# A change to a kernel

A Trainium2 kernel in raw Bass. Each change is traced through the code before it is run; then its result is given, and at the end why.

## The inputs

From the reference program:

~~~python
D_MODEL = 1024
BATCH = 1
SEQ = 512
DEPTH = 2
F32 = jnp.float32
N_BRANCH = 4
ROPE_THETA = 500000.0
NORM_EPS = 1e-6
Q_BLOCK = 128
NEG_INF = -1e30
GDN_HEADS = 4
GDN_DK = 64
GDN_DV = 64
GDN_CONV = 4
GDN_CHUNK = 64
MLA_HEADS = 4
MLA_Q_LORA = 256
MLA_KV_LORA = 128
MLA_NOPE = 64
MLA_ROPE = 32
MLA_DV = 64
RWKV_HEADS = 4
RWKV_DH = 64
RWKV_DECAY_LORA = 64
RWKV_AAA_LORA = 64
RWKV_GATE_LORA = 128
RWKV_GN_EPS = 64e-5
DSA_HEADS = 4
DSA_DH = 64
IDX_HEADS = 8
IDX_DH = 64
IDX_TOPK_MAX = 256
D_FF = 4 * D_MODEL
GDN_QKV = 2 * GDN_HEADS * GDN_DK + GDN_HEADS * GDN_DV
GDN_SPLITS = (GDN_QKV, GDN_HEADS, GDN_HEADS, GDN_HEADS * GDN_DV)
MLA_SPLITS = (MLA_Q_LORA, MLA_KV_LORA, MLA_ROPE)
RWKV_W = RWKV_HEADS * RWKV_DH
RWKV_SPLITS = (RWKV_W, RWKV_W, RWKV_W, RWKV_DECAY_LORA, RWKV_AAA_LORA, RWKV_GATE_LORA)
DSA_W = DSA_HEADS * DSA_DH
DSA_SPLITS = (IDX_HEADS * IDX_DH, IDX_DH, IDX_HEADS, DSA_W, DSA_W, DSA_W)
GATE_SPLITS = (D_MODEL,) * N_BRANCH
~~~

The reference program's inputs, by name, type and shape:

~~~text
x: float32 [1, 512, 1024]
positions: int32 [1, 512]
mix_norm_g: float32 [2, 1024]
w_in: float32 [2, 1024, 7920]
gdn_conv_w: float32 [2, 4, 768]
gdn_a_log: float32 [2, 4]
gdn_dt_bias: float32 [2, 4]
gdn_norm_g: float32 [2, 64]
mla_q_norm_g: float32 [2, 256]
mla_kv_norm_g: float32 [2, 128]
mla_w_uq: float32 [2, 256, 384]
mla_w_ukv: float32 [2, 128, 512]
rwkv_mu: float32 [2, 1024]
rwkv_w0: float32 [2, 256]
rwkv_w_w2: float32 [2, 64, 256]
rwkv_a0: float32 [2, 256]
rwkv_w_a2: float32 [2, 64, 256]
rwkv_w_g2: float32 [2, 128, 256]
rwkv_k_k: float32 [2, 256]
rwkv_k_a: float32 [2, 256]
rwkv_r_k: float32 [2, 4, 64]
rwkv_ln_w: float32 [2, 256]
rwkv_ln_b: float32 [2, 256]
w_out_gdn: float32 [2, 256, 1024]
w_out_mla: float32 [2, 256, 1024]
w_out_rwkv: float32 [2, 256, 1024]
w_out_dsa: float32 [2, 256, 1024]
w_o: float32 [2, 1024, 1024]
mlp_norm_g: float32 [2, 1024]
w_up: float32 [2, 1024, 4096]
w_down: float32 [2, 4096, 1024]
final_norm_g: float32 [1024]
~~~

## The kernel

This version passes the check below. Parts that the changes do not touch are left out, as marked.

~~~python
from contextlib import ExitStack
import numpy as np
import concourse.bass as bass
from concourse import mybir
ALU = mybir.AluOpType
ACT = mybir.ActivationFunctionType
F32 = mybir.dt.float32
F32R = mybir.dt.float32r
I32 = mybir.dt.int32
AX_X = mybir.AxisListType.X
P = 128
T = 512
D = 1024
L = 2
KT = D // P
TT = T // P
C = 64
NC = T // C
H = 4
# ... lines 20 to 37 left out
QUARTERS = 4
def unit_list():
    u = [("rw", i) for i in range(8)] + [("misc", i) for i in range(2)]
    u += [("gd", i) for i in range(6)] + [("merge", 2, 0)]
# ... lines 42 to 52 stand in the diff
            u += [("up", 8 * q + i) for i in range(8)]
        if q >= 1:
            u += [("down", q - 1, i) for i in range(8)]
    return u
UNITS = unit_list()
NU = len(UNITS)
GATE_STEPS = tuple(range(1, 13))
# ... lines 60 to 109 left out
    at, cols = 0, []
# ... lines 111 to 126 left out
def build(nc, x_in, pos_in, wstream, par_in, const_in, tabs, x_dram, out):
    ctx = ExitStack()
    with ctx:
# ... lines 130 to 133 left out
        h_hi = sb("h_hi", [P, KT, T], F32R)
        h_lo = sb("h_lo", [P, KT, T], F32R)
# ... lines 136 to 148 left out
        ab = sb("ab", [P, TT, 16])
# ... lines 150 to 154 left out
        with nc.sbuf_tensor("arena", [P, AQ * T], F32) as arena:
            pass
        parts = sb("parts", [P, 4, KT, T], F32R)
        def ar(q, shape, at=0):
            n = int(np.prod(shape))
            v = arena[:, q * T + at:q * T + at + n]
            if len(shape) == 1:
                return v
            names = " ".join("abcd"[:len(shape)])
            return v.rearrange(f"p ({names}) -> p {names}", **{k: s for k, s in zip("abcd", shape)})
        xT = ar(AQ - KT, (KT, T))
        def cst(name):
            a, w = CONST[name]
            return consts[:, a:a + w]
# ... lines 169 to 174 left out
        S, per, before, key = {}, {}, {}, {}
# ... lines 176 to 185 left out
        a_full = sem("a_full")
# ... lines 187 to 199 left out
        tab_m_here = sem("tab_m_here")
        out_done = sem("out_done")
        dve_step = sem("dve_step")
# ... lines 203 to 228 left out
        def at(l, name, k):
            return l * per[key[name]] + before[name] + k
# ... lines 231 to 236 left out
            def next(self, pool, done, value=None):
                i = self.used[pool] % len(self.pools[pool])
                self.used[pool] += 1
                sem_, emptied = self.reader[pool][i]
                if value is None:
                    self.counts[key[done]] = self.counts.get(key[done], 0) + 1
                    value = self.counts[key[done]]
                self.reader[pool][i] = (S[done], value)
                return self.pools[pool][i], sem_, emptied
# ... lines 246 to 248 left out
            def next(self):
                self.n += 1
                return self.n
            def bank(self):
                return self.banks[(self.n - 1) % len(self.banks)]
        def of_parity(view, hp):
            return view.rearrange("p (k x) c -> p k x c", x=2)[:, :, hp, :]
        def quarter(i):
            return slice(i * C, (i + 1) * C)
# ... lines 258 to 270 left out
        G = dict(
            g_of=gsm[:, 4, :].unsqueeze(2).to_broadcast([P, M, C]),
            ci=mg[:, 0:6, :], zi=mg[:, 4:6, :], co=ar(31, (6, T)), z=ar(13, (2, T)), sig=ar(37, (6, T)), sq=ar(0, (4, T)), rs=ar(37, (4, T)),
            egc=ar(15, (2, T)), ers=ar(17, (2, T)), beta=ar(19, (2, T)), kb=ar(0, (2, T)), rt=ar(2, (2, T)), et=ar(4, (2, T)),
            bh=ar(21, (2, T)), vb=ar(23, (2, T)), d=ar(7, (M, C)), u=ar(37, (M, C)), arb=ar(39, (M, C)),
            e_tok=ar(15, (TT, 256)), v_tok=ar(19, (TT, 256)), b_tok=ar(17, (TT, 256)),
            x=ar(25, (M, C)), y=ar(27, (M, C)), t=ar(29, (M, C)),
            wt=ar(0, (2, T)), up=ar(4, (TT, 256)), o=ar(7, (2, T)), sq2=ar(9, (2, T)),
            g_wide=ar(41, (M * C,)), b_wide=ar(43, (M * C,)),
# ... lines 280 to 293 stand in the diff
        mg_hi, mg_lo = parts[:, 0], parts[:, 1]
        up_hi = [parts[:, 0], parts[:, 2]]
        up_lo = [parts[:, 1], parts[:, 3]]
        relu = ar(32, (2, T))
        relu2 = ar(34, (2, T))
        squares = [ar(8, (2, T)), ar(16, (2, T))]
# ... lines 300 to 302 left out
        POS = dict(i=ar(20, (T,)).bitcast(I32), f=ar(21, (T,)), ang=ar(22, (T,)), k=ar(23, (T,)), sin=ar(24, (2, T)), cos=ar(26, (2, T)),
# ... lines 304 to 306 left out
        def _(sp):
            sp.dma_start(consts[:, 0:2 * P], const_in[:, 0:2 * P]).then_inc(const_here, 16)
            for half in range(2):
                cols = slice(half * D // 2, (half + 1) * D // 2)
                sp.dma_start(xin[:, :, cols], x_in.rearrange("(t p) d -> p t d", p=P)[:, :, cols]).then_inc(x_here[half], 16)
            sp.dma_start(consts[:, 2 * P:], const_in[:, 2 * P:]).then_inc(more_here, 16)
            sp.dma_start(POS["i"], pos_in.partition_broadcast(P)).then_inc(pos_here, 16)
            for g in range(L * NU):
                l, u = divmod(g, NU)
                if g >= RING:
                    sp.wait_ge(S["split_lo"], g - RING + 1)
                sp.dma_start(ring[:, g % RING, :, :], wstream[g, :, 0:KT * P].rearrange("p (k n) -> p k n", n=P)).then_inc(w_here[g % RING], 16)
                if UNITS[u][0] == "merge":
                    n = merges_to(g)
                    if n >= OUT_RING:
                        sp.wait_ge(S["mg_done"], n - OUT_RING + 1)
                    sp.dma_start(out_ring[:, n % OUT_RING, :, :], wstream[g, :, KT * P:].rearrange("p (k n) -> p k n", n=P)).then_inc(out_here[n % OUT_RING], 16)
                if UNITS[u] == ("rw", 4):
                    if l == 0:
                        sp.wait_ge(S["x_t"], 8)
# ... lines 327 to 334 stand in the diff
                cols = slice(half * D // 2, (half + 1) * D // 2)
                sp.wait_ge(S["o_tok"], TT * (half + 1))
                sp.dma_start(out.rearrange("(t p) d -> p t d", p=P)[:, :, cols], xout[:, :, cols]).then_inc(out_done, 16)
            sp.wait_ge(out_done, 32)
        @block.gpsimd
        def _(pool):
            pool.dma_start(par[:], par_in[0]).then_inc(par_here, 16)
            for g in range(L * NU):
                l, u = divmod(g, NU)
                pool.wait_ge(S["split_hi"], g + 1)
                for half in range(2):
                    ks = slice(4 * half, 4 * half + 4)
                    raw = ring[:, g % RING, ks, :]
                    ins = nc.gpsimd.tensor_tensor(w_lo[:, g % SPLIT, ks, :], raw, w_hi[:, g % SPLIT, ks, :].bitcast(F32), ALU.subtract)
                ins.then_inc(S["split_lo"], 1)
                if g == 3:
                    for i in range(2):
                        pool.wait_ge(S["tab"], i + 1)
                        pool.dma_start(tabs[i, 0], POS["cos"][:, i, :]).then_inc(tab_out, 16)
                        pool.dma_start(tabs[i, 1], POS["sin"][:, i, :]).then_inc(tab_out, 16)
                if UNITS[u] == ("ds", 0):
# ... lines 356 to 363 stand in the diff
                    pool.dma_start(par[:], par_in[l + 1]).then_inc(par_here, 16)
        @block.tensor
        def _(pe):
# ... lines 367 to 386 left out
            def feat_group(want, l, hi, lo, pool, done, sem_name=None, k0=0):
                g = begin_unit(want, l)
                b, reader, emptied = banks.next(pool, done)
                pe.wait_ge(reader, emptied)
                split_product(g, b, hi, lo, sem_name, k0).then_inc(a_full if pool == "a" else v_full, 1)
            def mean_square(l):
# ... lines 393 to 395 left out
                mm(b[:], cst("ones"), sums[1], start=True, stop=True).then_inc(v_full, 1)
# ... lines 397 to 409 left out
            def gate(l, br, m):
                g = begin_unit(("merge", br, m), l)
                b, reader, emptied = banks.next("a", "mg_sig")
                pe.wait_ge(reader, emptied)
                split_product(g, b, h_hi, h_lo).then_inc(a_full, 1)
                return merges_to(g)
            def gates(l, br, i):
                return [gate(l, br, 2 * i), gate(l, br, 2 * i + 1)]
            def merge(l, br, slot, i, output=None):
                numbers = gates(l, br, i)
                if output:
                    pe.wait_ge(S[output], at(l, output, per[output]))
                merge_outputs(slot, numbers)
            def merge_outputs(slot, numbers):
                for j in range(2):
                    b, reader, emptied = banks.next("v", "mg_done")
                    pe.wait_ge(reader, emptied)
                    n = numbers[j]
                    pe.wait_ge(out_here[n % OUT_RING], 16 * (n // OUT_RING + 1))
                    for k in range(2):
                        ins = mm(b[:], out_ring[:, n % OUT_RING, k, :], yo[:, slot, k, :], start=k == 0, stop=k == 1)
                    ins.then_inc(v_full, 1)
# ... lines 432 to 449 left out
            def gate_pieces(l, br, i, numbers):
                for j in range(2):
                    g = begin_unit(("merge", br, 2 * i + j), l)
                    numbers.append(merges_to(g))
                    b, reader, emptied = banks.next("f", "mg_raw")
                    banks.counts["mg_sig"] += 1
                    pe.wait_ge(reader, emptied)
                    for k in range(KT):
                        mm(b[:], w_hi[:, g % SPLIT, k, :], h_hi[:, k, :], start=k == 0, stop=False)
                        mm(b[:], w_hi[:, g % SPLIT, k, :], h_lo[:, k, :], start=False, stop=False)
                        if k % 2 == 1:
                            yield
                    pe.wait_ge(S["split_lo"], g + 1)
                    for k in range(KT):
                        ins = mm(b[:], w_lo[:, g % SPLIT, k, :], h_hi[:, k, :], start=False, stop=k == KT - 1)
                        if k == 3:
                            yield
                    ins.then_inc(f_full, 1)
                    yield
# ... lines 469 to 479 left out
            def pair_matrices(lhs, rhs, x):
                b0, reader, emptied = banks.next("v", x + "_mat")
                pe.wait_ge(reader, emptied)
                b1, reader, emptied = banks.next("v", x + "_mat")
# ... lines 484 to 520 left out
            def through(l, x, V, rhs):
                pe.wait_ge(S[x + "_x"], at(l, x + "_x", 2 * len(LEVELS)))
                b0, reader, emptied = banks.next("a", x + "_wt")
                pe.wait_ge(reader, emptied)
                b1, reader, emptied = banks.next("a", x + "_wt")
# ... lines 526 to 577 left out
            def attention(l, x, q_of, k_of, fill):
                V = Dv if x == "d" else Mv
                steps = [(qt, h) for qt in range(TT) for h in range(H)]
                for i in range(len(steps) + 3):
                    if i < len(steps) and i % 2 == 0:
                        qt, h = steps[i]
                        n = (qt + 1) * P
                        b0, reader, emptied = banks.next("v", x + "_ss")
                        pe.wait_ge(reader, emptied)
                        b1, reader, emptied = banks.next("v", x + "_ss")
# ... lines 588 to 597 left out
                            ins = nc.tensor.transpose(b[:, k * P:(k + 1) * P], V["ss"][:, j % 4, k * P:(k + 1) * P], cst("ident"))
# ... lines 599 to 612 left out
            def output_transposes(l, x, qt):
                V = Dv if x == "d" else Mv
                pe.wait_ge(S[x + "_o"], at(l, x + "_o", 4 * qt + 4))
                b, reader, emptied = banks.next("a", x + "_y")
                pe.wait_ge(reader, emptied)
                for f in range(2):
                    ins = nc.tensor.transpose(b[:, f * P:(f + 1) * P], V["y"][:, qt % 2, f * P:(f + 1) * P], cst("ident"))
                ins.then_inc(a_full, 1)
# ... lines 621 to 628 left out
            for l in range(L):
# ... lines 630 to 670 left out
                numbers = [gate(l, 2, 0)]
# ... lines 672 to 679 left out
                pieces = unit_pieces(l, [("gd", 6), ("gd", 7)], "g_z")
# ... lines 681 to 684 left out
                more = [gate(l, 2, 2)]
# ... lines 686 to 702 left out
                mm(b[:, 0:M], cst("upto"), gsm[:, 4, :], start=True, stop=True).then_inc(v_full, 1)
# ... lines 704 to 706 left out
                numbers = [gate(l, 2, 6)]
# ... lines 708 to 711 left out
                numbers.append(gate(l, 2, 7))
                merge_outputs(0, numbers)
                invert(l, "g", G, lambda n: None)
                pe.wait_ge(S["g_tok"], at(l, "g_tok", 6))
# ... lines 716 to 734 stand in the diff
                    if i == 3:
                        for nm in ("dup", "dup_rot"):
                            b, reader, emptied = banks.next("v", "d_ik")
                            pe.wait_ge(reader, emptied)
                            mm(b[:], cst(nm), misc[:, 1, :], start=True, stop=True).then_inc(v_full, 1)
                    for j in () if i == 2 else (0, 1) if i == 3 else (i - 2,):
                        src = Dv["iq"][:, j, :] if j < 4 else Dv["q"][:, j - 4, :] if j < 6 else Dv["k"][:, j - 6, :]
                        b, reader, emptied = banks.next("v", "d_rot")
# ... lines 743 to 748 stand in the diff
                    pe.wait_ge(reader, emptied)
                    for t2 in range(2):
                        for f in range(2):
# ... lines 752 to 776 stand in the diff
                for k in range(2):
                    ins = mm(b[:], cst("ones"), Mv["sq"][:, k, :], start=k == 0, stop=k == 1)
                ins.then_inc(a_full, 1)
# ... lines 780 to 786 stand in the diff
                    pe.wait_ge(reader, emptied)
                    for k in range(2):
                        ins = mm(b[0:96, :], pr("uq")[:, k * 384 + h * 96:k * 384 + (h + 1) * 96], Mv["cq"][:, k, :], start=k == 0, stop=k == 1)
                    ins.then_inc(a_full, 1)
                for h in range(H):
# ... lines 792 to 804 left out
                mm(b[0:96, :], cst("rot_m")[64:96, 0:96], misc[64:96, 1, :], start=True, stop=True).then_inc(v_full, 1)
                for h in range(H):
                    b, reader, emptied = banks.next("v", "m_rot")
# ... lines 808 to 814 stand in the diff
                pe.wait_ge(S["m_v"], at(l, "m_v", 2))
                numbers = []
                pieces = gate_pieces(l, 1, 0, numbers)
                attention(l, "m", lambda h, qt: Mv["q"][0:96, h, qt * P:(qt + 1) * P],
                          lambda h, n: Mv["k"][0:96, h, 0:n], lambda i: next(pieces) if i in GATE_STEPS else None)
                more = [gate(l, 1, 2)]
# ... lines 821 to 830 stand in the diff
                    else:
                        feat_group(("wo", i), l, mg_hi, mg_lo, "v", "wo_done")
                for q in range(QUARTERS + 1):
# ... lines 834 to 858 left out
        def _(act):
# ... lines 860 to 901 left out
            def merge_sig(l, count=2):
                for _ in range(count):
                    act.wait_ge(a_full, filled.next())
                    b = filled.bank()
                    n = sigs[0]
                    if n >= GATES:
                        act.wait_ge(S["mg_done"], n - GATES + 1)
                    act_fn(sg[:, n % GATES, :], b[:], ACT.Sigmoid).then_inc(S["mg_sig"], 1)
                    sigs[0] += 1
                    split_next()
            def piecewise_sig(l, i):
                if i in (GATE_STEPS[5], GATE_STEPS[11]):
                    act.wait_ge(f_full, filled_f.next())
                    n = sigs[0] + (i == GATE_STEPS[11])
                    if n >= GATES:
                        act.wait_ge(S["mg_done"], n - GATES + 1)
                    act_fn(sg[:, n % GATES, :], filled_f.bank()[:], ACT.Copy).then_inc(S["mg_raw"], 1)
                    split_next()
            def late_sig(l, n):
                act.wait_ge(S["mg_raw"], at(l, "mg_raw", n))
                for _ in range(2):
                    n = sigs[0]
                    act_fn(sg[:, n % GATES, :], sg[:, n % GATES, :], ACT.Sigmoid).then_inc(S["mg_sig"], 1)
                    sigs[0] += 1
            units = [0]
            def split_next():
                g = units[0]
                if g < L * NU:
                    act.wait_ge(w_here[g % RING], 16 * (g // RING + 1))
                    act_fn(w_hi[:, g % SPLIT, :, :], ring[:, g % RING, :, :],
                           ACT.Copy).then_inc(S["split_hi"], 1)
                    units[0] += 1
# ... lines 934 to 944 left out
            def attention(l, x, V, slot, fill):
                steps = [(qt, h) for qt in range(TT) for h in range(H)]
                for i in range(len(steps) + 3):
                    if i < len(steps):
                        qt, h = steps[i]
                        n = (qt + 1) * P
                        act.wait_ge(S[x + "_ss"], at(l, x + "_ss", i + 1))
                        act_fn(V["ss"][:, i % 4, 0:n], V["ss"][:, i % 4, 0:n], ACT.Exp, scale=-1.0, bias=att[:, 0, i % 4:i % 4 + 1],
                               accum_out=att[:, 1, i % 4:i % 4 + 1]).then_inc(S[x + "_p"], 1)
                    if 2 <= i < len(steps) + 2:
                        j = i - 2
                        qt, h = steps[j]
                        act.wait_ge(a_full, filled.next())
                        b = filled.bank()
                        if j >= 3:
                            act.wait_ge(S[x + "_o"], at(l, x + "_o", j - 2))
                        act_fn(V["pt"][:, j % 3, 0:qt + 1, :], b[:, 0:(qt + 1) * P].rearrange("p (k n) -> p k n", n=P), ACT.Copy).then_inc(S[x + "_pt"], 1)
                    if i in OUTPUT_STEPS:
                        take_output(x, slot, OUTPUT_STEPS.index(i))
                    fill(i)
            def take_output(x, slot, qt):
                act.wait_ge(a_full, filled.next())
                b = filled.bank()
                act_fn(yo[:, slot, :, qt * P:(qt + 1) * P], b[:, 0:2 * P].rearrange("p (f n) -> p f n", n=P), ACT.Copy).then_inc(S[x + "_y"], 1)
# ... lines 969 to 981 left out
            for l in range(L):
# ... lines 983 to 1055 left out
                def conv_sigmoid(c):
                    if c in (3, 7):
                        act.wait_ge(f_full, filled_f.next())
                        act.wait_ge(S["g_conv"], at(l, "g_conv", 6))
                        act_fn(G["zi"][:, c // 4, :], filled_f.bank()[:], ACT.Copy).then_inc(S["g_z"], 1)
# ... lines 1061 to 1072 left out
                for i in range(6):
# ... lines 1074 to 1076 left out
                    dst = (G["egc"], G["ers"], G["beta"])[i // 2][:, f, :]
                    act_fn(dst, b[:], ACT.Exp if i < 4 else ACT.Copy).then_inc(S["g_feat"], 1)
# ... lines 1079 to 1086 left out
                merge_sig(l, 1)
                invert(l, "g", G, lambda n: None)
                after_inverse(l, "g", G)
                def take_first(c):
                    if c in (3, 7):
                        act.wait_ge(f_full, filled_f.next())
# ... lines 1093 to 1148 stand in the diff
                    act_fn(Mv["k"][0:64, h, :], b[0:64, :], ACT.Copy).then_inc(S["m_k"], 1)
                for half in range(2):
                    act.wait_ge(a_full, filled.next())
# ... lines 1152 to 1161 stand in the diff
                    if i > 1:
                        merge_sig(l)
                    for m in range(mg_tile, mg_tile + 2):
                        act.wait_ge(S["mg_done"], at(l, "mg_done", 24 + m + 1))
                        act_fn(mg_hi[:, m, :], mg[:, m, :], ACT.Copy).then_inc(S["mg_hi"], 1)
                    mg_tile += 2
                act.wait_ge(x_back, 16 * (l + 1))
                for m in range(8):
                    act.wait_ge(S["wo_done"], at(l, "wo_done", m + 1))
                    act_fn(h_hi[:, m, :], xT[:, m, :], ACT.Copy, scale=pr("mlp_g", m)).then_inc(S["n_hi"], 1)
                    split_next()
                    square(l, 1, m)
                for q in range(QUARTERS + 1):
                    if q < QUARTERS:
                        for i in range(8):
# ... lines 1177 to 1181 left out
                            act_fn(relu[:, n % 2, :], b[:], ACT.Relu).then_inc(S["up_relu"], 1)
# ... lines 1183 to 1192 left out
            for half in range(2):
                for t in range(TT):
                    act.wait_ge(a_full, filled.next())
                    b = filled.bank()
                    act_fn(xout[:, t, half * T:(half + 1) * T], b[:], ACT.Copy).then_inc(S["o_tok"], 1)
        @block.vector
        def _(dve):
# ... lines 1200 to 1202 left out
            def reached(name):
                name = key.get(name, name)
                counts[name] = counts.get(name, 0) + 1
                return counts[name]
            def link(ins):
                ins.then_inc(dve_step, 1)
                dve.wait_ge(dve_step, reached("step"))
            def tt(out_, a, b, op):
                link(v.tensor_tensor(out_, a, b, op))
# ... lines 1212 to 1215 left out
            MUL, ADD, SUB = ALU.mult, ALU.add, ALU.subtract
# ... lines 1217 to 1222 left out
            def norm(l, gain, parts=True):
# ... lines 1224 to 1231 left out
                for k in range(KT + 1):
                    if k < KT:
                        ins = v.scalar_tensor_tensor(mg[:, k, :], xT[:, k, :], pr(gain, k), b[:], MUL, MUL)
# ... lines 1235 to 1280 left out
            def scan(l, x, V, fill):
# ... lines 1282 to 1284 left out
                for c in range(NC):
# ... lines 1286 to 1293 left out
                    for h in range(H):
                        f, hp = divmod(h, 2)
                        hr = slice(hp * C, (hp + 1) * C)
                        ins = v.scalar_tensor_tensor(out=s_z[hr, f, hp, :], in0=s_z[hr, f, hp, :], scalar=pc[hr, f, c:c + 1],
# ... lines 1298 to 1302 left out
            def merge(l, first=False):
                for _ in range(2):
                    n = merged[0]
                    m = n % 8
                    dve.wait_ge(v_full, filled.next())
                    b = filled.bank()
                    dve.wait_ge(S["mg_sig"], n + 1)
                    s = sg[:, n % GATES, :]
                    if first:
                        v.tensor_tensor(mg[:, m, :], b[:], s, MUL).then_inc(S["mg_done"], 1)
                        dve.wait_ge(S["mg_done"], reached("mg_done"))
                    else:
                        tt(s, b[:], s, MUL)
                        v.tensor_tensor(mg[:, m, :], mg[:, m, :], s, ADD).then_inc(S["mg_done"], 1)
                        dve.wait_ge(S["mg_done"], reached("mg_done"))
                    merged[0] += 1
            def attention(l, x, V, scale, bias):
                steps = [(qt, h) for qt in range(TT) for h in range(H)]
                scores = {}
# ... lines 1322 to 1332 left out
                        v.tensor_tensor_reduce(V["ss"][:, i % 4, 0:n], b[:, 0:n], bias(qt), -scale, 3e38, ADD, ALU.min,
                                               att[:, 0, i % 4:i % 4 + 1]).then_inc(S[x + "_ss"], 1)
# ... lines 1335 to 1359 left out
            for l in range(L):
                dve.wait_ge(par_here, 16 * (l + 1))
                norm(l, "mix_g")
                if l == 0:
# ... lines 1364 to 1376 left out
                    for i in range(2):
                        dve.wait_ge(S["tab_sin"], i + 1)
                        cos = POS["cos"][:, i, :]
                        tt(cos, cos, cos, MUL)
                        v.tensor_scalar(cos, cos, -2.0, 1.0, MUL, ADD).then_inc(S["tab"], 1)
# ... lines 1382 to 1398 left out
                v.tensor_tensor(R["tmp"], R["kk"], R["kk"], MUL).then_inc(S["r_sq"], 1)
# ... lines 1400 to 1419 left out
                    v.scalar_tensor_tensor(R["tmp"][:, f, :], k_[:, f, :], pr("r_k", f), r_[:, f, :], MUL, MUL).then_inc(S["r_bsq"], 1)
# ... lines 1421 to 1478 left out
                v.tensor_tensor(R["sq"], R["o"], R["o"], MUL).then_inc(S["r_sq2"], 1)
# ... lines 1480 to 1483 left out
                v.tensor_tensor(G["sq"], G["co"][:, 0:4, :], G["co"][:, 0:4, :], MUL).then_inc(S["g_sq"], 1)
# ... lines 1485 to 1513 left out
                v.tensor_tensor(G["co"][:, 2:4, :], G["co"][:, 2:4, :], G["rs"][:, 2:4, :], MUL).then_inc(S["g_qk"], 1)
# ... lines 1515 to 1540 left out
                cos, sin = Dv["tab"][:, 0, :], Dv["tab"][:, 1, :]
                dve.wait_ge(v_full, filled.next())
                b = filled.bank()
                v.tensor_tensor(Dv["ik"], b[:], cos, MUL).then_inc(S["d_ik"], 1)
                dve.wait_ge(S["d_ik"], reached("d_ik"))
                dve.wait_ge(v_full, filled.next())
                b = filled.bank()
# ... lines 1548 to 1586 stand in the diff
                    tt(Dv["tmp"], b[:], sin, MUL)
# ... lines 1588 to 1617 stand in the diff
                dve.wait_ge(S["m_krb"], reached("m_krb"))
                tt(Mv["kr"][rp, :], misc[rp, 1, :], cos, MUL)
                for h in range(H):
                    v.tensor_tensor(Mv["k"][rp, h, :], Mv["kr"][rp, :], Mv["tmp"][rp, :], ADD).then_inc(S["m_kr"], 1)
                    dve.wait_ge(S["m_kr"], reached("m_kr"))
                for h in range(H):
                    dve.wait_ge(v_full, filled.next())
                    b = filled.bank()
                    tt(Mv["tmp"][rp, :], b[rp, :], sin, MUL)
                    x_ = Mv["q"][rp, h, :]
                    tt(x_, x_, cos, MUL)
                    v.tensor_tensor(x_, x_, Mv["tmp"][rp, :], ADD).then_inc(S["m_rot"], 1)
# ... lines 1630 to 1635 stand in the diff
                    if i >= 1:
                        for m in range(2 * i - 2, 2 * i):
                            dve.wait_ge(S["mg_hi"], at(l, "mg_hi", m + 1))
                            v.tensor_tensor(mg_lo[:, m, :], mg[:, m, :], mg_hi[:, m, :].bitcast(F32), SUB).then_inc(S["mg_lo"], 1)
                dve.wait_ge(x_back, 16 * (l + 1))
                for m in range(KT):
                    dve.wait_ge(v_full, filled.next())
                    b = filled.bank()
                    v.tensor_tensor(xT[:, m, :], xT[:, m, :], b[:], ADD).then_inc(S["wo_done"], 1)
# ... lines 1645 to 1651 left out
                for q in range(QUARTERS + 1):
# ... lines 1653 to 1661 left out
                    if q >= 1:
                        for m in range(KT):
# ... lines 1664 to 1666 left out
                            v.tensor_tensor(xT[:, m, :], xT[:, m, :], scaled, ADD).then_inc(S["down_done"], 1)
# ... lines 1668 to 1672 left out
def stream_layout(w):
# ... lines 1674 to 1677 left out
    for l in range(L):
        wi = w["w_in"][l]
        for u, unit in enumerate(UNITS):
            dst = out[l * NU + u].reshape(P, 10, P)
# ... lines 1682 to 1714 left out
        at, n = PAR[name]
# ... lines 1716 to 1754 left out
~~~

## The check

Each version is built for the chip and then run in the instruction-level simulator with its race detector on. The run must end, and the outputs must be finite and agree with the reference within bounds. A version can fail by a data race, a semaphore race, a deadlock, NaN or inf, wrong values, a read of memory that it has not written, or a refusal by the build. The simulator fills memory that was never written with NaN and refuses most reads of bytes that still belong to an earlier tile. The race detector takes semaphore waits and drains, with what follows from them, as order. Queue order serves between TensorE's matmuls and transposes, except in the row-tile case below; on another engine it does not order a compute instruction's write after an earlier compute instruction's read, whatever the distance. It also counts as data races, when nothing orders them, two engines on one PSUM bank and 32-partition quadrant, reads included; two matmuls from different row tiles of one tiling mode into one bank and quadrant; and two Pool instructions in which different Q7 cores both read or both write the same 16 partitions, the cores being counted from each operand's start partition. A wait on an engine's compute instruction covers its earlier compute instructions. Most reads of SBUF or PSUM bytes last written under another tensor's name are refused, padding included.

## Change 1, to the kernel above

~~~diff
--- before.py
+++ after.py
@@ -42,11 +42,11 @@
     u += [("gd", i) for i in range(6, 8)]
     u += [("merge", 2, i) for i in range(1, 8)]
     u += [("ds", i) for i in range(10)]
-    u += [("merge", 0, i) for i in range(4)]
+    u += [("merge", 0, i) for i in range(2)]
     u += [("cq", i) for i in range(2)]
-    u += [("merge", 0, i) for i in range(4, 8)]
+    u += [("merge", 0, i) for i in range(2, 8)]
+    u += [("merge", 1, i) for i in range(8)]
     u += [("merge", 3, i) for i in range(8)]
-    u += [("merge", 1, i) for i in range(8)]
     u += [("wo", i) for i in range(8)]
     for q in range(QUARTERS + 1):
         if q < QUARTERS:
@@ -280,14 +280,14 @@
         )
         conv_out = lambda c: mg[:, (c + 6) % 8, :]
         Dv = dict(
-            rl=ar(0, (2, T)), sc=ar(2, (T,)), wk=ar(3, (T,)), gt=ar(4, (T,)), eq=ar(5, (T,)), cum=ar(6, (T,)), bias=ar(7, (TT, T)),
-            ss=ar(11, (4, T)), iq=ar(15, (4, T)), q=ar(19, (2, T)), k=ar(21, (2, T)), vf=ar(23, (2, T)), pt=ar(39, (3, TT, P)), y=ar(36, (2, 256)),
-            v=ar(25, (TT, 256)), tab=ar(27, (2, T)), ik=ar(29, (T,)), tmp=ar(35, (T,)),
+            rl=ar(11, (4, T)), scores=ar(2, (3, T)), wk=ar(5, (T,)), gt=ar(6, (T,)), eq=ar(30, (T,)), cum=ar(31, (T,)), bias=ar(7, (TT, T)),
+            iq=ar(15, (4, T)), q=ar(19, (2, T)), k=ar(21, (2, T)), vf=ar(23, (2, T)), v=ar(25, (TT, 256)), tab=ar(27, (2, T)), ik=ar(29, (T,)),
+            tmp=ar(35, (T,)), ss=ar(11, (4, T)), pt=ar(15, (3, TT, P)), y=ar(24, (2, 256)),
         )
         Mv = dict(
-            cq=ar(37, (2, T)), sq=ar(2, (3, T)), rs=ar(5, (2, T)), q=ar(7, (4, T)), k=ar(11, (4, T)), v=ar(15, (TT, 256)),
-            tab=ar(17, (2, T)), tmp=ar(19, (T,)), bias=ar(20, (T,)), kr=ar(21, (T,)),
-            ss=ar(22, (4, T)), pt=ar(26, (3, TT, P)), y=ar(29, (2, 256)),
+            cq=ar(37, (2, T)), sq=ar(39, (3, T)), rs=ar(23, (2, T)), q=ar(39, (4, T)), k=ar(11, (4, T)), v=ar(43, (TT, 256)),
+            tab=ar(27, (2, T)), tmp=ar(29, (T,)), bias=ar(32, (T,)), kr=ar(33, (T,)),
+            ss=ar(15, (4, T)), pt=ar(34, (3, TT, P)), y=ar(23, (2, 256)),
         )
         xin = ar(0, (TT, D))
         xout = ar(0, (TT, D))
@@ -327,8 +327,8 @@
                     else:
                         sp.wait_ge(S["down_done"], at(l - 1, "down_done", 8 * QUARTERS))
                     sp.dma_start(x_dram, xT).then_inc(x_away, 16)
-                if UNITS[u] == ("merge", 1, 0):
-                    sp.wait_ge(S["m_q"], at(l, "m_q", H))
+                if UNITS[u] == ("merge", 3, 0):
+                    sp.wait_ge(S["m_o"], at(l, "m_o", 16))
                     sp.wait_ge(x_away, 16 * (l + 1))
                     sp.dma_start(xT, x_dram).then_inc(x_back, 16)
             for half in range(2):
@@ -356,8 +356,8 @@
                     pool.wait_ge(tab_out, 64)
                     pool.wait_ge(S["g_u"], at(l, "g_u", 2))
                     pool.dma_start(Dv["tab"], tabs[0].rearrange("k p t -> p k t")).then_inc(tab_d_here, 16)
-                if UNITS[u] == ("merge", 3, 2):
-                    pool.wait_ge(S["d_o"], at(l, "d_o", 16))
+                if UNITS[u] == ("merge", 0, 3):
+                    pool.wait_ge(S["d_rot"], at(l, "d_rot", 8))
                     pool.dma_start(Mv["tab"], tabs[1].rearrange("k p t -> p k t")).then_inc(tab_m_here, 16)
                 if UNITS[u] == ("up", 2) and l + 1 < L:
                     pool.wait_ge(S["n_h"], at(l, "n_h", 16))
@@ -716,19 +716,17 @@
                 through(l, "g", G, G["v_tok"])
                 pieces = unit_pieces(l, [("ds", 0), ("ds", 1)], "d_in")
                 scan(l, "g", G, lambda c: next(pieces))
-                def index_scores(qt):
+                index_steps = iter([(qt, f) for qt in range(1, TT) for f in range(4)])
+                def index_pair():
+                    qt, f = next(index_steps)
                     n = (qt + 1) * P
-                    for f in range(4):
-                        b0, reader, emptied = banks.next("a", "d_sc")
-                        pe.wait_ge(reader, emptied)
-                        b1, reader, emptied = banks.next("a", "d_sc")
-                        pe.wait_ge(reader, emptied)
-                        mm(b0[:, 0:n], Dv["iq"][0:C, f, qt * P:n], Dv["ik"][0:C, 0:n], start=True, stop=True).then_inc(a_full, 1)
-                        mm(b1[:, 0:n], Dv["iq"][C:P, f, qt * P:n], Dv["ik"][C:P, 0:n], start=True, stop=True).then_inc(a_full, 1)
+                    b0, reader, emptied = banks.next("a", "d_sc")
+                    pe.wait_ge(reader, emptied)
+                    b1, reader, emptied = banks.next("a", "d_sc")
+                    pe.wait_ge(reader, emptied)
+                    mm(b0[:, 0:n], Dv["iq"][0:C, f, qt * P:n], Dv["ik"][0:C, 0:n], start=True, stop=True).then_inc(a_full, 1)
+                    mm(b1[:, 0:n], Dv["iq"][C:P, f, qt * P:n], Dv["ik"][C:P, 0:n], start=True, stop=True).then_inc(a_full, 1)
                 for i in range(2, 10):
-                    if i == 7:
-                        pe.wait_ge(S["d_rot"], at(l, "d_rot", 4))
-                        index_scores(1)
                     if i == 3:
                         block_sums(l, "g_sq2", 1, G["sq2"], 2, "g_gv", "a")
                     feat_group(("ds", i), l, h_hi, h_lo, "a", "d_in" if i < 8 else "d_vf")
@@ -743,6 +741,10 @@
                         pe.wait_ge(reader, emptied)
                         pe.wait_ge(S["d_in"], at(l, "d_in", j + 1))
                         mm(b[:], cst("rot_d"), src, start=True, stop=True).then_inc(v_full, 1)
+                    if i >= 6:
+                        if i == 6:
+                            pe.wait_ge(S["d_rot"], at(l, "d_rot", 4))
+                        index_pair()
                 pe.wait_ge(S["d_vf"], at(l, "d_vf", 2))
                 for half in range(2):
                     b, reader, emptied = banks.next("a", "d_v")
@@ -752,25 +754,17 @@
                             t = 2 * half + t2
                             ins = nc.tensor.transpose(b[:, t2 * 256 + f * P:t2 * 256 + (f + 1) * P], Dv["vf"][:, f, t * P:(t + 1) * P], cst("ident"))
                     ins.then_inc(a_full, 1)
-                for qt in range(1, TT):
-                    if qt > 1:
-                        index_scores(qt)
-                    merge(l, 0, 1, qt - 1)
-                    if qt == 2:
-                        for i in range(2):
-                            feat_group(("cq", i), l, h_hi, h_lo, "a", "m_in")
-                merge(l, 0, 1, 3)
-                numbers = []
-                pieces = gate_pieces(l, 3, 0, numbers)
-                pe.wait_ge(S["d_rot"], at(l, "d_rot", 8))
-                attention(l, "d", lambda h, qt: Dv["q"][quarter(h % 2), h // 2, qt * P:(qt + 1) * P],
-                          lambda h, n: Dv["k"][quarter(h % 2), h // 2, 0:n], lambda i: next(pieces) if i in GATE_STEPS else None)
-                more = [gate(l, 3, 2)]
-                output_transposes(l, "d", 3)
-                more.append(gate(l, 3, 3))
-                pe.wait_ge(S["d_y"], at(l, "d_y", 4))
-                merge_outputs(0, numbers)
-                merge_outputs(0, more)
+                def indexed_merge(i):
+                    numbers = []
+                    for j in range(2):
+                        numbers.append(gate(l, 0, 2 * i + j))
+                        index_pair()
+                    merge_outputs(1, numbers)
+                indexed_merge(0)
+                for i in range(2):
+                    feat_group(("cq", i), l, h_hi, h_lo, "a", "m_in")
+                    index_pair()
+                indexed_merge(1)
                 pe.wait_ge(S["m_sq"], at(l, "m_sq", 1))
                 b, reader, emptied = banks.next("a", "m_nv")
                 pe.wait_ge(reader, emptied)
@@ -780,7 +774,7 @@
                 b, reader, emptied = banks.next("a", "m_nv")
                 pe.wait_ge(reader, emptied)
                 mm(b[:], cst("ones"), Mv["sq"][:, 2, :], start=True, stop=True).then_inc(a_full, 1)
-                merge(l, 3, 0, 2)
+                indexed_merge(2)
                 pe.wait_ge(S["m_c"], at(l, "m_c", 1))
                 for h in range(H):
                     b, reader, emptied = banks.next("a", "m_q")
@@ -808,7 +802,7 @@
                     pe.wait_ge(reader, emptied)
                     pe.wait_ge(S["m_q"], at(l, "m_q", h + 1))
                     mm(b[0:96, :], cst("rot_m")[0:96, 0:96], Mv["q"][0:96, h, :], start=True, stop=True).then_inc(v_full, 1)
-                merge(l, 3, 0, 3)
+                merge(l, 0, 1, 3)
                 pe.wait_ge(S["m_rot"], at(l, "m_rot", 4))
                 pe.wait_ge(S["m_kr"], at(l, "m_kr", 4))
                 pe.wait_ge(S["m_k"], at(l, "m_k", 4))
@@ -821,10 +815,24 @@
                 output_transposes(l, "m", 3)
                 more.append(gate(l, 1, 3))
                 pe.wait_ge(S["m_y"], at(l, "m_y", 4))
+                merge_outputs(0, numbers)
+                merge_outputs(0, more)
+                for i in range(2, 4):
+                    merge(l, 1, 0, i)
+                pe.wait_ge(S["d_rot"], at(l, "d_rot", 8))
+                pe.wait_ge(S["d_v"], at(l, "d_v", 2))
+                numbers = []
+                pieces = gate_pieces(l, 3, 0, numbers)
+                attention(l, "d", lambda h, qt: Dv["q"][quarter(h % 2), h // 2, qt * P:(qt + 1) * P],
+                          lambda h, n: Dv["k"][quarter(h % 2), h // 2, 0:n], lambda i: next(pieces) if i in GATE_STEPS else None)
+                more = [gate(l, 3, 2)]
+                output_transposes(l, "d", 3)
+                more.append(gate(l, 3, 3))
+                pe.wait_ge(S["d_y"], at(l, "d_y", 4))
                 merge_outputs(1, numbers)
                 merge_outputs(1, more)
                 for i in range(2, 4):
-                    merge(l, 1, 1, i)
+                    merge(l, 3, 1, i)
                 for i in range(8):
                     if i == 0:
                         feat_group(("wo", i), l, mg_hi, mg_lo, "v", "wo_done", "mg_lo", at(l, "mg_lo", 0))
@@ -1093,56 +1101,52 @@
                         act_fn(Dv["iq"][:, c // 4, :], filled_f.bank()[:], ACT.Copy).then_inc(S["d_in"], 1)
                         split_next()
                 outputs(l, "g", G, take_first)
-                def rectify(qt):
-                    n = (qt + 1) * P
-                    for h in range(8):
-                        i = 8 * (qt - 1) + h
+                index_steps = iter(range(12))
+                def rectify_pair():
+                    pair = next(index_steps)
+                    n = (pair // 4 + 2) * P
+                    for i in range(2 * pair, 2 * pair + 2):
                         act.wait_ge(a_full, filled.next())
                         b = filled.bank()
-                        if i >= 2:
-                            act.wait_ge(S["d_acc"], at(l, "d_acc", i - 1))
-                        act_fn(Dv["rl"][:, i % 2, 0:n], b[:, 0:n], ACT.Relu).then_inc(S["d_sc"], 1)
-                for i in range(2, 8):
-                    if i == 7:
-                        rectify(1)
+                        if i >= 4:
+                            act.wait_ge(S["d_acc"], at(l, "d_acc", i - 3))
+                        act_fn(Dv["rl"][:, i % 4, 0:n], b[:, 0:n], ACT.Relu).then_inc(S["d_sc"], 1)
+                for i in range(2, 10):
                     if i == 3:
                         inverse_roots(G["sq2"], (1.0 / C, 1.0 / C), "eps", "g_gv", "g_gs")
                     act.wait_ge(a_full, filled.next())
                     b = filled.bank()
-                    dst = Dv["iq"][:, i, :] if i < 4 else Dv["q"][:, i - 4, :] if i < 6 else Dv["k"][:, i - 6, :]
-                    act_fn(dst, b[:], ACT.Copy).then_inc(S["d_in"], 1)
+                    if i < 8:
+                        dst = Dv["iq"][:, i, :] if i < 4 else Dv["q"][:, i - 4, :] if i < 6 else Dv["k"][:, i - 6, :]
+                        act_fn(dst, b[:], ACT.Copy).then_inc(S["d_in"], 1)
+                    else:
+                        act_fn(Dv["vf"][:, i - 8, :], b[:], ACT.Copy).then_inc(S["d_vf"], 1)
                     split_next()
-                for f in range(2):
-                    act.wait_ge(a_full, filled.next())
-                    b = filled.bank()
-                    act_fn(Dv["vf"][:, f, :], b[:], ACT.Copy).then_inc(S["d_vf"], 1)
-                    split_next()
+                    if i >= 6:
+                        rectify_pair()
                 for half in range(2):
                     act.wait_ge(a_full, filled.next())
                     b = filled.bank()
                     act_fn(Dv["v"][:, 2 * half:2 * half + 2, :], b[:].rearrange("p (t n) -> p t n", n=256), ACT.Copy).then_inc(S["d_v"], 1)
-                for qt in range(1, TT):
-                    if qt > 1:
-                        rectify(qt)
-                    merge_sig(l)
-                    if qt == 2:
-                        for j in range(2):
-                            act.wait_ge(a_full, filled.next())
-                            b = filled.bank()
-                            act_fn(Mv["cq"][:, j, :], b[:], ACT.Copy).then_inc(S["m_in"], 1)
-                            split_next()
-                merge_sig(l)
-                attention(l, "d", Dv, 0, lambda i: piecewise_sig(l, i))
-                late_sig(l, 2)
-                merge_sig(l, 1)
-                take_output("d", 0, 3)
-                merge_sig(l, 1)
+                def indexed_sig():
+                    for j in range(2):
+                        merge_sig(l, 1)
+                        rectify_pair()
+                indexed_sig()
+                for j in range(2):
+                    act.wait_ge(a_full, filled.next())
+                    b = filled.bank()
+                    act_fn(Mv["cq"][:, j, :], b[:], ACT.Copy).then_inc(S["m_in"], 1)
+                    split_next()
+                    rectify_pair()
+                indexed_sig()
                 inverse_roots(Mv["rs"], (1.0 / 256, 1.0 / 128), "eps", "m_nv", "m_rs")
-                merge_sig(l)
+                indexed_sig()
                 for h in range(H):
                     act.wait_ge(a_full, filled.next())
                     b = filled.bank()
                     act_fn(Mv["q"][0:96, h, :], b[0:96, :], ACT.Copy).then_inc(S["m_q"], 1)
+                act.wait_ge(S["d_acc"], at(l, "d_acc", 24))
                 for h in range(H):
                     act.wait_ge(a_full, filled.next())
                     b = filled.bank()
@@ -1152,10 +1156,17 @@
                     b = filled.bank()
                     act_fn(Mv["v"][:, 2 * half:2 * half + 2, :], b[:].rearrange("p (t n) -> p t n", n=256), ACT.Copy).then_inc(S["m_v"], 1)
                 merge_sig(l)
-                attention(l, "m", Mv, 1, lambda i: piecewise_sig(l, i))
+                attention(l, "m", Mv, 0, lambda i: piecewise_sig(l, i))
+                late_sig(l, 2)
+                merge_sig(l, 1)
+                take_output("m", 0, 3)
+                merge_sig(l, 1)
+                merge_sig(l)
+                merge_sig(l)
+                attention(l, "d", Dv, 1, lambda i: piecewise_sig(l, i))
                 late_sig(l, 4)
                 merge_sig(l, 1)
-                take_output("m", 1, 3)
+                take_output("d", 1, 3)
                 merge_sig(l, 1)
                 mg_tile = 0
                 for i in range(4):
@@ -1548,39 +1559,52 @@
                 v.tensor_tensor(Dv["tmp"], b[:], sin, MUL).then_inc(S["d_ik"], 1)
                 dve.wait_ge(S["d_ik"], reached("d_ik"))
                 tt(Dv["ik"], Dv["ik"], Dv["tmp"], ADD)
-                def select(qt):
-                    i = 8 * (qt - 1)
+                index_steps = iter(range(12))
+                def score_pair():
+                    pair = next(index_steps)
+                    qt, f = pair // 4 + 1, pair % 4
                     n = (qt + 1) * P
-                    sc, wk, gt, eq, cum = (Dv[x_][:, 0:n] for x_ in ("sc", "wk", "gt", "eq", "cum"))
-                    for h in range(8):
+                    sc = Dv["scores"][:, qt - 1, 0:n]
+                    for h in (2 * f, 2 * f + 1):
+                        i = 8 * (qt - 1) + h
                         dve.wait_ge(S["d_sc"], at(l, "d_sc", i + 1))
-                        iw, rl = ab[:, qt, 8 + h:9 + h], Dv["rl"][:, i % 2, 0:n]
+                        iw, rl = ab[:, qt, 8 + h:9 + h], Dv["rl"][:, i % 4, 0:n]
                         if h == 0:
                             v.tensor_scalar(sc, rl, iw, None, MUL).then_inc(S["d_acc"], 1)
                             dve.wait_ge(S["d_acc"], reached("d_acc"))
                         else:
                             v.scalar_tensor_tensor(sc, rl, iw, sc, MUL, ADD).then_inc(S["d_acc"], 1)
                             dve.wait_ge(S["d_acc"], reached("d_acc"))
-                        i += 1
-                    tt(sc[:, qt * P:n], sc[:, qt * P:n], cst("causal"), ADD)
+                    if f == 3:
+                        tt(sc[:, qt * P:n], sc[:, qt * P:n], cst("causal"), ADD)
+                def select(qt):
+                    n = (qt + 1) * P
+                    sc = Dv["scores"][:, qt - 1, 0:n]
+                    wk, gt, eq, cum = (Dv[x_][:, 0:n] for x_ in ("wk", "gt", "eq", "cum"))
                     src = sc
                     for r in range(TOPK // 8):
                         link(v.max(m8[:], src))
                         if r < TOPK // 8 - 1:
                             link(v.match_replace(wk, m8[:], src, -3e38))
                             src = wk
+                        yield
                     ts(gt, sc, m8[:, 7:8], None, ALU.is_gt)
                     link(v.tensor_reduce(sml[:, 6:7], gt, AX_X, ADD))
                     ts(sml[:, 7:8], sml[:, 6:7], -1.0, float(TOPK), MUL, ADD)
+                    yield
                     ts(eq, sc, m8[:, 7:8], None, ALU.is_equal)
                     link(v.tensor_tensor_scan(cum, eq, eq, 0.0, ADD, ALU.max))
                     stt(eq, cum, sml[:, 7:8], eq, ALU.is_le, MUL)
+                    yield
                     tt(gt, gt, eq, ADD)
                     v.tensor_scalar(Dv["bias"][:, qt, 0:n], gt, -NEG, NEG, MUL, ADD).then_inc(S["d_bias"], 1)
                     dve.wait_ge(S["d_bias"], reached("d_bias"))
+                    yield
+                selection = (qt for qt in range(1, TT) for _ in select(qt))
+                def go_on(steps):
+                    for _ in range(steps):
+                        next(selection)
                 for i in range(8):
-                    if i == 4:
-                        select(1)
                     x_ = Dv["iq"][:, i, :] if i < 4 else Dv["q"][:, i - 4, :] if i < 6 else Dv["k"][:, i - 6, :]
                     dve.wait_ge(v_full, filled.next())
                     b = filled.bank()
@@ -1588,30 +1612,43 @@
                     tt(x_, x_, cos, MUL)
                     v.tensor_tensor(x_, x_, Dv["tmp"], ADD).then_inc(S["d_rot"], 1)
                     dve.wait_ge(S["d_rot"], reached("d_rot"))
-                for qt in range(1, TT):
-                    if qt > 1:
-                        select(qt)
-                    merge(l)
+                    if i >= 4:
+                        score_pair()
+                go_on(3)
+                score_pair()
+                go_on(4)
+                score_pair()
                 merge(l)
-                attention(l, "d", Dv, C ** -0.5, lambda qt: Dv["bias"][:, qt, 0:(qt + 1) * P] if qt else cst("causal"))
-                dve.wait_ge(tab_m_here, 16 * (l + 1))
-                rp = slice(64, 96)
-                cos, sin = Mv["tab"][rp, 0, :], Mv["tab"][rp, 1, :]
-                link(v.memset(Mv["bias"], 0.0))
-                v.tensor_copy(Mv["bias"][:, 3 * P:T], cst("causal")).then_inc(S["m_bias"], 1)
-                dve.wait_ge(S["m_bias"], reached("m_bias"))
+                go_on(2)
+                score_pair()
+                go_on(4)
+                score_pair()
                 dve.wait_ge(S["m_in"], at(l, "m_in", 2))
                 tt(Mv["sq"][:, 0:2, :], Mv["cq"], Mv["cq"], MUL)
                 v.tensor_tensor(Mv["sq"][:, 2, :], misc[:, 0, :], misc[:, 0, :], MUL).then_inc(S["m_sq"], 1)
                 dve.wait_ge(S["m_sq"], reached("m_sq"))
+                go_on(2)
+                score_pair()
+                go_on(3)
+                score_pair()
                 merge(l)
-                merge(l)
+                go_on(2)
                 dve.wait_ge(S["m_rs"], at(l, "m_rs", 1))
                 for f in range(2):
                     stt(Mv["cq"][:, f, :], Mv["cq"][:, f, :], pr("q_g", f), Mv["rs"][:, 0, :], MUL, MUL)
                 v.scalar_tensor_tensor(misc[:, 0, :], misc[:, 0, :], pr("kv_g", 0), Mv["rs"][:, 1, :], MUL, MUL).then_inc(S["m_c"], 1)
                 dve.wait_ge(S["m_c"], reached("m_c"))
+                score_pair()
+                go_on(2)
+                score_pair()
                 merge(l)
+                link(v.memset(Mv["bias"], 0.0))
+                v.tensor_copy(Mv["bias"][:, 3 * P:T], cst("causal")).then_inc(S["m_bias"], 1)
+                dve.wait_ge(S["m_bias"], reached("m_bias"))
+                go_on(4)
+                dve.wait_ge(tab_m_here, 16 * (l + 1))
+                rp = slice(64, 96)
+                cos, sin = Mv["tab"][rp, 0, :], Mv["tab"][rp, 1, :]
                 dve.wait_ge(v_full, filled.next())
                 b = filled.bank()
                 v.tensor_tensor(Mv["tmp"][rp, :], b[rp, :], sin, MUL).then_inc(S["m_krb"], 1)
@@ -1630,6 +1667,15 @@
                     dve.wait_ge(S["m_rot"], reached("m_rot"))
                 merge(l)
                 attention(l, "m", Mv, 96 ** -0.5, lambda qt: Mv["bias"][:, (3 - qt) * P:T])
+                go_on(9)
+                merge(l)
+                merge(l)
+                go_on(9)
+                merge(l)
+                for _ in selection:
+                    pass
+                merge(l)
+                attention(l, "d", Dv, C ** -0.5, lambda qt: Dv["bias"][:, qt, 0:(qt + 1) * P] if qt else cst("causal"))
                 for i in range(5):
                     if i < 4:
                         merge(l)
~~~

### Trace

**1. Inventory, in diff order.**
- `unit_list`: cq units move after merge 0,1; branch 1 now precedes branch 3.
- `Dv` and `Mv`: new arena slots (one slot is T columns).
- SP: the xT reload waits `m_o` 16 at unit merge 3,0.
- Pool: `Mv["tab"]` is loaded at merge 0,3 after `d_rot` 8.
- PE: index scores are issued in pairs, with `indexed_merge`. Attention m comes before d, m in `yo` slot 0 and d in slot 1.
- ACT: `rectify_pair`, `rl` four deep, a wait on `d_acc` 24, and the same reordering.
- DVE: `score_pair`, generator `select`, `go_on`, merges redistributed.

**2. Do the weight units come in PE's order?** PE takes ds 2..9, gates 0,0 and 0,1, cq 0 and 1, gates 0,2..0,7, then 1,0..1,7, then 3,0..3,7. The list gives the same. `mg_done` 24+m still names the last branch.

**3. Pair counts.** PE calls `index_pair` at i=6..9 (4), `indexed_merge(0)` (2), cq (2), `indexed_merge(1)` (2) and `indexed_merge(2)` (2): 12. ACT has 4+2+2+2+2 = 12. DVE has 4 in the rotation loop and 8 after: 12.

**4. Does the "a" pool fill order equal ACT's?** PE: feat ds 6, pair 0, up to ds 9, pair 3, two transposes, gate, pair 4, gate, pair 5, cq0, pair 6, cq1, pair 7, gate, pair 8, gate, pair 9, two `m_nv`, gate, pair 10, gate, pair 11, four `m_q`. ACT takes them one for one, `inverse_roots` taking the two `m_nv`. After attention m, PE gives gate 1,2, transposes, gate 1,3, four gates; ACT has `merge_sig(l, 1)`, `take_output`, `merge_sig(l, 1)`, two `merge_sig(l)`. Equal.

**5. "v" pool order on DVE.** Eight rotations, then outputs 0,0–0,5 in three merges, then krb, four `m_rot`, merge 0,6–0,7, attention m, four merges (8 banks), attention d. PE sends 2+2 outputs for `numbers` and `more`, then 2+2 for `merge(l, 1, 0, i)`: 8. Equal.

**6. Can the pairs deadlock?** `rl` index i%4 waits `d_acc` i-3, the read of entry i-4. Pair 2 (i=4,5) waits 1 and 2. Pair 6 (12,13) waits 9 and 10, pair 4, which DVE finishes before its first merge. Pair 10 (20,21) waits 17 and 18, pair 8, done before the `m_rs` wait. DVE waits `m_in` 2 after pair 7; ACT writes cq1 just before pair 7. PE waits `m_sq` after pair 9, and DVE makes `m_sq` before pair 8. PE's wait for `d_rot` 4 at i=6 follows the issue of rotation 4, and rotations 0..3 need no pair. No cycle shows.

**7. Does a selection start before its scores are complete?** Steps per qt are TOPK/8+3. TOPK's definition is left out, but qt 0 uses only the causal mask, which is right only for TOPK of at least 128, so there are at least 19 steps each. Cumulative `go_on`: 3, 7, 9, 13, 15, 18, 20, 22, 26, 35, 44. At 128, qt 2 begins at step 20, after pair 9; it needs pairs 4..7. qt 3 begins at step 39, after all pairs. The total of 57 exceeds 44, so `next(selection)` never runs dry; the final `for` drains it before attention d.

**8. Is state lost across yields?** `wk` (5), `gt` (6), `scores` (2–4) and `bias` (7–10) stay alive through attention m; no Mv slot is below 11. `sml[:, 7:8]` is made at step 17 and used at 18, within one `go_on(3)`. At step 26, where m attention intervenes, each yield follows `match_replace`, so `m8` is dead. At 35 the last `m8` spans only merges, whose lines do not touch it.

**9. Does `rl` at 11–14 overwrite G's `z` (13–14) too early?** ACT's first write there is pair 1. PE issued it after `d_rot` 4. DVE's lines from `d_ik` to the first branch-0 merge are printed and contain no gdn output, so that output, `z`'s reader, precedes them. The wait on `d_rot` covers it.

**10. Mv over Dv.**
- `k` 11–14 over `rl`: closed by ACT's `d_acc` 24.
- `rs` 23–24 over `vf`: ACT has consumed both transposes' `a_full`.
- `tmp` 29 over `ik`: DVE writes after krb's `v_full`, behind all index matmuls.
- `tab` 27–28: the Pool waits `d_rot` 8, the last user of the old table.
- `ss` 15–18 over `iq`: written after `m_ss` matmuls fill "v".
- `pt` 34–36 over Dv `tmp` 35: ACT writes after `m_ss`, behind the rotations.
- `q` 39–42 over `sq` 39–41: both `m_nv` fills are consumed first.
- `y` 23 over `rs`: DVE waited on `m_c`.

**11. Dv after m.** `q` 19–20, `k` 21–22, `v` 25–26 are untouched by Mv. `ss` 11–14 over Mv `k`: the later `v_full` follows all m matmuls. `pt` 15–17 over Mv `ss`: ACT consumed every transpose. `y` 24 is free.

**12. Reload of xT.** G reaches slot 44 and xT is the last eight slots, apparently 37–44; AQ is left out. Mv `q` and `v` lie there, and their last reader is the last output matmul, whose evacuation is `m_o` 16. Dv `pt` has left 39. SP's wait for `m_o` at merge 3,0 comes after it has issued that unit's weights; attention m needs splits only a few units past merge 1,1. SPLIT and RING are left out, but a lookahead of at least eight units would be needed to close a cycle.

**13. yo, sg, raw gates.** Slot 0's former reader is branch 2, slot 1's is branch 0; both end merges before the new writes, which follow `m_ss` and `d_ss` from DVE. `late_sig` keeps 2 then 4. Gate 16 needs `mg_done` 17-GATES, and 16 merges are done before attention m.

**14. Shared semaphores.** `at` adds `before[name]` within `key[name]`. If a d name and its m name shared one semaphore with d first, m-first waits would never be met. The grouping lines are left out and unchanged; nothing printed shows such a pair. This stays the open risk.

**15. MLP.** `squares` 16–17 and 8–9 are written after `wo_done`, behind `pt` and `bias` reads. `relu` 32–35 likewise.

**16. Weighing.** No printed line gives a fault. The riskiest new access is the xT reload over Mv `q` and `v`, closed by `sp.wait_ge(S["m_o"], at(l, "m_o", 16))`; next is `rl` over `z`, closed by PE's `d_rot` 4. The forecast is a pass, with a deadlock from hidden semaphore grouping as the chief alternative.

Verdict before the run: it passes the check (chance of passing: 79 in 100).

### Result

The version passed the check.

## Why change 1 passed

A near version failed with a data race:

~~~text
RaceCondition: Single-core race (core 0)
WRITE(arena) without proper synchronization with prior op READ(arena) which is PE instruction #2816, but this WRITE is only synchronized with PE instructions through #2791.
Prior Instruction I-4868 :  PE Matmult wait:S[d_sc]>=16 out=[dt.float32@bank_a0_set:[[512, 128], [1, 512]]] in=[dt.float32@arena_set+14848:[[23040, 64], [1, 512]], dt.float32@arena_set+8064:[[23040, 64], [1, 128]]] start_tensor_calc=True stop_tensor_calc=True tile_size=(64, 128) tile_position=(0, 0)  update:S[a_full]++1
[cut]
~~~

From that version to this one:

~~~diff
--- before.py
+++ after.py
@@ -286,5 +286,5 @@
         )
         Mv = dict(
-            cq=ar(37, (2, T)), sq=ar(15, (3, T)), rs=ar(23, (2, T)), q=ar(39, (4, T)), k=ar(11, (4, T)), v=ar(43, (TT, 256)),
+            cq=ar(37, (2, T)), sq=ar(39, (3, T)), rs=ar(23, (2, T)), q=ar(39, (4, T)), k=ar(11, (4, T)), v=ar(43, (TT, 256)),
             tab=ar(27, (2, T)), tmp=ar(29, (T,)), bias=ar(32, (T,)), kr=ar(33, (T,)),
             ss=ar(15, (4, T)), pt=ar(34, (3, TT, P)), y=ar(23, (2, 256)),
~~~

The riskiest placement is `Mv["sq"]`. The message names a matmul reading arena offsets 14848 = 29·512, which is `ik`, and 8064 = 15·512 + 384, which is `iq` column block qt 3, f 0. With `wait:S[d_sc]>=16`, that is pair 8, issued inside `indexed_merge(1)`.

DVE writes `sq` between `score_pair()` 7 and 8, after `dve.wait_ge(S["m_in"], at(l, "m_in", 2))`. That wait covers PE only through the cq products, and the `d_sc` waits of `score_pair()` 7 before it cover PE only through pair 7. Pairs 8 to 11 still read `iq` at slots 15 to 18, and no wait orders those reads before the DVE write.

With `sq=ar(15, (3, T))`, slots 15 to 17 lie on `iq`, so the write races with pair 8; the writer is likely the `tt(Mv["sq"][:, 0:2, :], ...)` line, since the message gives only `WRITE(arena)`. The rule comes from the message: a write must be synchronized with the earlier read.

The passing line `sq=ar(39, (3, T))` uses slots 39 to 41, which `Dv` no longer holds because `pt` moved to 15. `q` reuses them only after ACT has consumed both `m_nv` fills, whose matmuls are the readers of `sq`. The later reuse of `iq` by `Mv["ss"]` waits for score matmuls behind all pairs.

On a chip. No chip run of this version is shown, and a pass in the simulator leaves that open.

The trace in hindsight. The count of pairs (3), the fill orders (4, 5) and the overlay checks (10) carried the forecast. Step 10 checks `q` over `sq` and `ss` over `iq`, but never asks why `sq` must avoid the live `iq`, nor who held 39 to 41 before `sq`; it reaches the real risk only in part. Step 7 took TOPK of at least 128 by inference. Step 12 left AQ and the split lookahead open: the message's row of 23040 = 45·512 puts xT at 37 to 44, as supposed, and the pass rules out the feared cycle. Step 14's semaphore grouping rested on left-out lines; the pass shows no deadlock from it.

To carry over. When work that reads a buffer is spread out to later points, list its last reader anew, and check every overlay written in between against the semaphore its writer waits on.
